# A change to a kernel

A Trainium2 kernel in raw Bass. Each change is traced through the code before it is run; then its result is given, and at the end why.

## The inputs

From the reference program:

~~~python
D_MODEL = 1024
BATCH = 1
SEQ = 256
DEPTH = 2
BRANCH_WIDTH = 512
N_BRANCHES = 3
SWA_Q_HEADS = 8
SWA_KV_HEADS = 2
SWA_GROUP = SWA_Q_HEADS // SWA_KV_HEADS
SWA_HEAD_DIM = BRANCH_WIDTH // SWA_Q_HEADS
WINDOW = 128
N_BUCKETS = 32
MAX_DISTANCE = 128
CONV_CHANNELS = BRANCH_WIDTH
CONV_WIDTH = 31
MLA_HEADS = 8
MLA_Q_RANK = 256
MLA_KV_RANK = 128
MLA_NOPE_DIM = 64
MLA_ROPE_DIM = 32
MLA_V_DIM = BRANCH_WIDTH // MLA_HEADS
ROPE_THETA = 10000.0
Q_BLOCK = 128
D_FF = 4 * D_MODEL
EPS = 1e-6
NEG_INF = -1e30
IN_SPLIT_SIZES = (
    SWA_Q_HEADS * SWA_HEAD_DIM,
    SWA_KV_HEADS * SWA_HEAD_DIM,
    SWA_KV_HEADS * SWA_HEAD_DIM,
    2 * CONV_CHANNELS,
    MLA_Q_RANK,
    MLA_KV_RANK,
    MLA_ROPE_DIM,
    N_BRANCHES * D_MODEL,
)
IN_COLS = sum(IN_SPLIT_SIZES)
IN_SPLIT_POINTS = tuple(sum(IN_SPLIT_SIZES[: i + 1]) for i in range(len(IN_SPLIT_SIZES) - 1))
GRID_W = 64
CTX_LEN = 256
RET_HEADS = 4
RET_DK = 128
RET_DV = 128
RET_CHUNK = 128
NA_HEADS = 8
def setup_inputs(seed=0):
    out = dict(first_inputs(seed))
    for name, value in second_inputs(seed + 1).items():
        if name != "x":
            out[name + "_2"] = value
    return out
def setup_inputs(seed=0):
    import zlib
    import numpy as np
    out = dict(_drawn_inputs(seed))
    spreads = {}
    factors = {'swa_sinks': 7.705,
     'g_q_norm': 8.0,
     'g_kv_norm': 4.817,
     'b_dw': 2.871,
     'b_conv_ln': 5.753,
     'ctx_2': 3.421,
     'b_mod_2': 5.042,
     'ab_log_decay_2': 28.64,
     'ab_rpb_2': 64.0,
     'pool_scale_2': 5.812,
     'moe_b_r1_2': 40.706,
     'moe_b_r2_2': 46.406}
    for name, (base, spread) in spreads.items():
        noise = np.random.default_rng([zlib.crc32(name.encode()), seed]).standard_normal(out[name].shape)
        drawn = base * np.exp(spread * noise) if base else spread * noise
        out[name] = jnp.asarray(drawn.astype(out[name].dtype))
    for name, factor in factors.items():
        out[name] = (out[name] * factor).astype(out[name].dtype)
    return out
~~~

## The kernel

This version passes the check below. Parts that the changes do not touch are left out, as marked.

~~~python
from contextlib import ExitStack
import numpy as np
import concourse.bass as bass
from concourse import mybir
F32 = mybir.dt.float32
F32R = mybir.dt.float32r
I32 = mybir.dt.int32
ALU = mybir.AluOpType
ACT = mybir.ActivationFunctionType
AX = mybir.AxisListType
P = 128
T = 256
# ... lines 13 to 26 left out
EXPERTS, GROUPS, PER_GROUP = 32, 4, 8
# ... lines 28 to 75 left out
SLOTS = 64
MAX_ROUNDS = T // SLOTS
# ... lines 78 to 99 left out
CONST, N_CONST = columns([
    ("ident", P), ("ones", P), ("mask_cur", P), ("mask_prev", P), ("lower", P),
    ("swap64", P), ("fold64", 36), ("before", P), ("slot_no", SLOTS), ("full", MAX_ROUNDS), ("na_mask", GRID), ("rope_freq", 1), ("rope_sign", 1), ("sum4", 2 * MOD_CHUNKS), ("left_f", 2), ("left_b", 2),
# ... lines 103 to 106 left out
def bucket_thresholds():
    n = np.arange(0, 4096)
# ... lines 109 to 112 left out
def shape_constants():
    p = np.arange(P)
    c = np.zeros((P, N_CONST), np.float32)
    def put(name, v):
        a, b = CONST[name]
        c[:, a:b] = v
    put("ident", np.eye(P))
    put("ones", 1.0)
    put("mask_cur", np.where(p[None, :] <= p[:, None], 0.0, NEG))
# ... lines 122 to 128 stand in the diff
    qc, kc = (p % GRID)[:, None], np.arange(GRID)[None, :]
    w0 = np.clip(qc - 8, 0, GRID - 16)
    put("na_mask", np.where((kc >= w0) & (kc < w0 + 16), 0.0, NEG))
    freq = np.exp(np.float32(-np.log(10000.0)) * np.arange(16, dtype=np.float32) / np.float32(16))
    put("rope_freq", freq[p % 16][:, None])
    put("rope_sign", np.where(p % 32 < 16, -1.0, 1.0)[:, None])
    token = p[:, None] + P * np.arange(2)[None, :]
    put("sum4", p[:, None] % 32 == np.arange(2 * MOD_CHUNKS)[None, :])
    put("left_f", T - 1 - token)
    put("left_b", token)
    put("rank4", np.tile(np.arange(GROUPS, 0, -1), 2)[None, :])
    put("rank8", np.tile(np.arange(PER_GROUP, 0, -1), 2)[None, :])
# ... lines 141 to 144 left out
    d = (np.arange(384)[None, :] - P) - p[:, None]
# ... lines 146 to 148 left out
    put2("dec_f", np.arange(T)[None, :] + 1)
    put2("dec_b", T - np.arange(T)[None, :])
    t = np.arange(T)
    inv = np.float32(10000.0) ** (-np.arange(32, dtype=np.float32) / np.float32(32))
# ... lines 153 to 165 left out
class Signals:
# ... lines 167 to 170 left out
    def sem(self, kind):
        if kind not in self.sems:
            self.sems[kind] = self.stack.enter_context(self.nc.semaphore(kind))
        return self.sems[kind]
    def give(self, ins, kind, *key):
        assert self.owner.setdefault(kind, self.engine) == self.engine, f"{kind}: one engine raises a semaphore"
        self.count[kind] = self.count.get(kind, 0) + 1
        if key:
            self.at[(kind, *key)] = (kind, self.count[kind])
        ins.then_inc(self.sem(kind), 1)
        return self.count[kind]
    def note(self, event, kind, value):
        self.at[event] = (kind, value)
    def of(self, *event):
        if self.counted:
            return self.counted[event]
        return self.at.get(event, ("not_counted_yet", 1))
    def wait(self, eng, *event):
        kind, value = self.of(*event)
        eng.wait_ge(self.sem(kind), value)
    def value(self, *event):
        kind, value = self.of(*event)
        assert kind == event[0] or not self.counted, f"{event}: raised as {kind}"
        return value
    def base(self, kind, value=None):
# ... lines 196 to 198 left out
def two_blocks_kernel(nc, stream, experts, tokens, ctx_tokens, params, consts, consts2, positions,
                      na_bias, out, counted):
    stack = ExitStack()
    with stack:
        def sb(name, shape, dt=F32):
            return stack.enter_context(nc.sbuf_tensor(name, shape, dt))
        S = Signals(nc, stack, counted)
        shared = {"ring": [P, RING, CW], "h": [P, KT, T], "scratch": [P, KT, T], "arena": [P, 14464], "smax": [P, 6, 512],
                  "wide": [P, 8192]}
        with ExitStack() as first_names:
            whole = {n: first_names.enter_context(nc.sbuf_tensor(n, v, F32)) for n, v in shared.items()}
        split = {n: sb(f"{n}_split", v, F32R) for n, v in shared.items()}
# ... lines 211 to 216 left out
        smax = whole["smax"]
        stat = sb("stat", [P, 2, 512])
        small = sb("small", [P, 384])
# ... lines 220 to 228 left out
        def cst(name, i=0, n=None):
            a, b = CONST[name]
            return con[:, a + i:(b if n is None else a + i + n)]
        ident, ones = cst("ident"), cst("ones")
# ... lines 233 to 247 left out
        HI = carve(split["arena"], [("up", 2, CW // 2), ("down", 2, CW // 2)])
# ... lines 249 to 251 left out
        B, BS = carve(arena, b_spec), carve(split["arena"], b_spec)
        PL = carve(arena, [("weights", 8, T), ("band", 8, T)])
        PL["rows"] = wide[:, 2048:4096].rearrange("p (a b) -> p a b", a=4)
        gates = wide[:, 0:24 * T].rearrange("p (a b) -> p a b", a=24)
        wbias = wide[:, 24 * T:32 * T].rearrange("p (h a b) -> p h a b", h=HEADS, a=2)
        AB_HIGH = [split["ring"][:, HIGH_SLOT, 2048 * b:2048 * b + 2048] for b in range(2)]
        w2_spec = [("ctx", KT, T), ("ctx_high", KT, T), ("apart", 512), ("decay", RET, 384), ("qd", 8, T)]
        W2, W2S = carve(wide, w2_spec), carve(split["wide"], w2_spec)
# ... lines 260 to 262 left out
        V_HIGH = carve(split["ring"][:, VALUE_SLOT, :], [("h", KT, T), ("y", KT, T)])
        Y_HIGH = V_HIGH.pop("y")
        V_HIGH["ctx"] = W2S["ctx_high"]
        V_LOW = {"h": split["h"], "ctx": W2S["ctx"]}
        m_spec = [("by_token", 2, D), ("gathered", KT, GROUP_OF * SLOTS), ("place", 2, GROUP_OF * SLOTS),
                  ("weighted", 2, GROUP_OF * 2 * SLOTS), ("turned", 2, 512), ("y", 512), ("silu", T), ("hidden", T)]
        M, MS = carve(wide, m_spec), carve(split["wide"], m_spec)
        m2_spec = [("place", 2, GROUP_OF * SLOTS), ("weighted", 2, GROUP_OF * 2 * SLOTS), ("y_low", 512)]
        M2, M2S = (carve(v.rearrange("p a b -> p (a b)"), m2_spec) for v in (scratch, split["scratch"]))
        rows_low = split["smax"][:, 2:6, :]
        slot_weight = small[:, 112:114]
        place_split = [MS["place"], M2S["place"]]
# ... lines 275 to 286 left out
        def load_expert_chunk(eng, S, i, pair, q):
            n = i * EXPERTS * EXPERT_CHUNKS + q
            chunk = experts[bass.ds(pair * PAIR_CHUNKS + n, 1), :, :].rearrange("a p c -> p (a c)")
            at = 0
            for piece in expert_slots[q % EXPERT_RING]:
                c = piece.shape[1]
# ... lines 293 to 299 stand in the diff
        def flat2(v):
            return v.rearrange("p a b -> p (a b)")
        def rounds_of(eng, i):
            S.wait(eng, "rounds", i)
            return eng.value_load(rounds_i[0:1, 0:1], min_val=1, max_val=MAX_ROUNDS)
# ... lines 305 to 326 left out
        def bank_of(*fill):
            kind_bank = S.of("bank", *fill)
# ... lines 329 to 347 left out
        def filled(ins, *fill):
            S.give(ins, "filled", *fill)
# ... lines 350 to 355 left out
        def _(sp):
# ... lines 357 to 365 left out
            def load_experts(i):
# ... lines 367 to 400 left out
                S.wait(sp, "rounds", i)
                more = sp.value_load(rounds_i[0:1, 1:2], min_val=0, max_val=MAX_ROUNDS - 1)
                rounds_more.append(more)
                with sp.If(more > 0):
                    with sp.Fori(0, more) as rnd:
# ... lines 406 to 411 left out
            while n < N_CHUNKS:
# ... lines 413 to 417 left out
                if mlp:
                    kind, done = S.of("mlp_done_base", mlp[0])
# ... lines 420 to 448 left out
        def _(pe):
# ... lines 450 to 455 left out
            def product(dst, terms, first=True):
                for i, (a, b) in enumerate(terms):
                    mm = pe.matmul(dst, a, b, start=(first and i == 0), stop=(i == len(terms) - 1))
                return mm
            def over_features(src, tiles, *fill, halves=1, squares_of=None):
                bank = open_bank(pe, *fill)
                if squares_of:
                    for k in range(0, tiles[0], 2):
                        S.wait(pe, squared_by(squares_of, k // 2), *squares_of, k // 2)
                        for q in range(k, k + 2):
                            mm = pe.matmul(bank[:, 0:T], ones, src(0, q), start=(q == 0), stop=(q == tiles[0] - 1))
                    filled(mm, *fill)
                    return
                for j in range(halves):
                    mm = product(bank[:, j * T:(j + 1) * T], [(ones, src(j, k)) for k in range(tiles[j])])
# ... lines 471 to 478 left out
            def column_pair(src, n, col, *fill):
                w = chunk(n).rearrange("p (k c) -> p k c", k=KT)
                bank = open_bank(pe, *fill)
                for j in range(2):
                    c = (col + j) * P
                    mm = product(bank[:, j * T:(j + 1) * T], [(w[:, k, c:c + P], src[:, k, :]) for k in range(KT)])
                filled(mm, *fill)
            pe.wait_ge(S.sem("consts_landed"), 16)
            def in_pair(l, pair):
# ... lines 488 to 490 left out
                for j in range(2):
                    c = ((pair % 2) * 2 + j) * P
                    if pair == 2 and j == 1:
                        for t in range(2):
                            mm = product(bank[:, T + t * P:T + (t + 1) * P],
# ... lines 496 to 501 left out
                    elif not (pair == 4 and j == 1):
                        mm = product(bank[:, j * T:(j + 1) * T], [(w[:, k, c:c + P], h[:, k, :]) for k in range(KT)])
                filled(mm, "in", l, pair)
                used_with(n, *S.at[("filled", "in", l, pair)])
            def latent_up(l):
# ... lines 507 to 512 left out
                for i in range(2):
                    bank = open_bank(pe, "qn", l, i)
                    for j in range(2):
                        c = (2 * i + j) * P
                        mm = product(bank[:, j * T:(j + 1) * T], [(wq[:, k, c:c + P], cq[:, k, :]) for k in range(2)])
                    filled(mm, "qn", l, i)
                for i in range(2):
                    bank = open_bank(pe, "qp", l, i)
                    for j in range(2):
                        c = 512 + 256 * j + i * P
                        mm = product(bank[:, j * T:(j + 1) * T], [(wq[:, k, c:c + P], cq[:, k, :]) for k in range(2)])
                    filled(mm, "qp", l, i)
                for i in range(2):
                    bank = open_bank(pe, "kn", l, i)
                    for j in range(2):
                        c = (2 * i + j) * P
                        mm = product(bank[:, j * T:(j + 1) * T], [(wkv[:, c:c + P], ckv)])
                    filled(mm, "kn", l, i)
                for t in range(2):
                    bank = open_bank(pe, "vc", l, t)
                    mm = product(bank[:, :], [(ckv[:, t * P:(t + 1) * P], wkv[:, 512:1024])])
                    filled(mm, "vc", l, t)
                used_with(n, *S.at[("filled", "vc", l, 1)])
            def scores(l, u):
# ... lines 537 to 551 left out
                for t, (c0, c1, nk) in enumerate([(0, P, P), (P, 3 * P, T)]):
                    mm = product(bank[:, c0:c1], [(q[:, t * P:(t + 1) * P], k[:, 0:nk]) for q, k in pairs])
                filled(mm, "s", l, u)
            def turn(l, u):
                S.wait(pe, "probs", l, u)
                bank = open_bank(pe, "t", l, u)
                for i in range(3):
                    mm = transposed(bank[:, i * P:(i + 1) * P], smax[:, u % 4, i * P:(i + 1) * P])
# ... lines 560 to 569 left out
            def weigh(l, u):
# ... lines 571 to 575 left out
                pT = smax[:, 4 + u % 2, :]
                product(bank[a:a + HD, 0:P], [(v[:, 0, c:c + HD], pT[:, 0:P])])
                mm = product(bank[a:a + HD, P:T], [(v[:, 0, c:c + HD], pT[:, P:T]), (v[:, 1, c:c + HD], pT[:, T:3 * P])])
# ... lines 579 to 642 left out
                    mm.then_inc(S.sem("filled"), 1)
# ... lines 644 to 692 left out
            def turn_mod(l):
                S.wait(pe, "mod_copied", l)
                S.wait(pe, "x_added", l, "mlp", 2)
                for t in range(4):
                    n = 2 * MOD_CHUNKS
                    mm = pe.matmul(sums[2][:, n * t:n * t + n], A["mod_rows"][:, t * P:(t + 1) * P], cst("sum4"),
                                   start=True, stop=True)
                S.give(mm, "mod_turned", l)
            def block_1(l):
# ... lines 702 to 711 left out
                over_features(lambda j, k: smax[:, 3 + j, k * T:(k + 1) * T], [2, 1], "sum", "latent", l, halves=2)
# ... lines 713 to 755 left out
            def ab_weights(n, half, buf):
                pe.wait_ge(S.sem("ab_low"), S.value("ab_low", n, half))
                lo = split["ring"][:, slot_of(n), 2048 * half:2048 * half + 2048].rearrange("p (k c) -> p k c", k=4)
# ... lines 759 to 772 left out
            def project(name, half, of=("h", "ctx"), then=None):
                n = AB_CHUNK[name]
                hi, lo = ab_weights(n, half, half)
                for out_name, src, rows in ab_fills[name]:
                    if src not in of:
                        continue
                    S.wait(pe, f"{src}_split", half)
                    for i in range(2):
# ... lines 781 to 783 left out
                        mm = (row_half if rows else feature_half)(
# ... lines 785 to 789 left out
                last_name = [v for v in ab_fills[name] if v[1] in of][-1][0]
                if "h" not in of:
# ... lines 792 to 798 left out
            def swapped(which):
                for i in range(2):
                    pe.wait_ge(S.sem("projected"), S.value("projected", which, i))
                    bank = open_side(pe, "swap", which, i)
                    for j in range(2):
                        mm = product(bank[:, j * T:(j + 1) * T], [(cst("swap64"), B[which][:, 2 * i + j, :])])
# ... lines 805 to 820 left out
            for d in range(2):
                bank = open_side(pe, "state", d)
                for hd in range(RET):
                    pe.wait_ge(S.sem("keys_decayed"), S.value("keys_decayed", d, hd))
                    kd = smax[:, (4 * d + hd) % 6, 0:2 * P].rearrange("p (t c) -> p t c", t=2)
                    mm = product(bank[:, hd * P:(hd + 1) * P],
# ... lines 827 to 831 left out
            for hd in range(RET):
# ... lines 833 to 836 left out
                for j in range(2):
                    mm = product(bank[:, j * T:(j + 1) * T], [(B["rk"][:, hd, j * P:(j + 1) * P], B["rq"][:, hd, :])])
                filled(mm, "att", hd)
            project("nk", 0)
            for i in range(2):
                bank = open_side(pe, "ret", i)
                for j in range(2):
# ... lines 844 to 848 left out
                    at = smax[:, 2 + hd, :]
                    mm = product(bank[:, j * T:(j + 1) * T],
# ... lines 851 to 853 left out
            def head_sums(what, src, ready):
                for i in range(2):
                    S.wait(pe, *ready, i)
                    bank = open_side(pe, what, "head", i)
                    for j in range(2):
                        mm = product(bank[:, j * T:(j + 1) * T], [(ones, src(2 * i + j))])
# ... lines 860 to 863 left out
            head_sums("sum2", lambda hd: smax[:, hd // 2, T * (hd % 2):T * (hd % 2) + T], ("squares", "head"))
# ... lines 865 to 867 left out
            def na_scores(u):
# ... lines 869 to 875 left out
                product(bank[:, 0:T], [(q, B["nk"][a:a + HD, hd // 2, :])])
                mm = product(bank[:, T:2 * T], [(q, B["nkc"][a:a + HD, hd // 2, :])])
                filled(mm, "s", "na", u)
            def na_turn(u):
                S.wait(pe, "probs", "na", u)
                bank = open_bank(pe, "t", "na", u)
                for i in range(4):
                    mm = transposed(bank[:, i * P:(i + 1) * P], smax[:, u % 4, i * P:(i + 1) * P])
                filled(mm, "t", "na", u)
            def na_weigh(u):
# ... lines 886 to 888 left out
                pT = smax[:, 4 + u % 2, :]
# ... lines 890 to 895 left out
                mm = product(sums[u // 4 % 2][a:a + HD, q:q + P],
# ... lines 897 to 936 left out
            def layer_norm_sums(i, s):
                bank = open_bank(pe, "sum", "post", i, s)
                for b in range(4):
                    pe.wait_ge(S.sem("added"), S.value("added", i, s, b))
                    for k in (2 * b, 2 * b + 1):
                        mm = pe.matmul(bank[:, 0:T], ones, x[:, k, :], start=(k == 0), stop=(k == KT - 1))
                filled(mm, "sum", "post", i, s)
                bank = open_bank(pe, "sum2", "post", i, s)
                for b in range(4):
                    pe.wait_ge(S.sem("post_squares"), S.value("post_squares", i, s, b))
                    for k in (2 * b, 2 * b + 1):
                        mm = pe.matmul(bank[:, 0:T], ones, scratch[:, k, :], start=(k == 0), stop=(k == KT - 1))
                filled(mm, "sum2", "post", i, s)
            def moe(i):
# ... lines 951 to 958 left out
                def rows(t, half):
                    bank = open_bank(pe, "rows", i, t, half)
                    for k in range(4):
                        mm = transposed(bank[:, k * P:(k + 1) * P], h[:, 4 * half + k, t * P:(t + 1) * P])
                    filled(mm, "rows", i, t, half)
                rows(0, 0)
# ... lines 965 to 968 left out
                for t in range(2):
                    mm = product(bank[:, t * 64:t * 64 + 36], [(stat[0:100, 0, T + t * P:T + (t + 1) * P], cst("fold64")[0:100])])
                filled(mm, "router", i)
                rows(1, 0)
                rows(0, 1)
                rows(1, 1)
# ... lines 975 to 985 stand in the diff
                    ins.then_inc(S.sem(f"moe{i}_{kind}"), 1)
                def landed(pair, q):
                    n = 16 * len(expert_slots[q % EXPERT_RING])
                    raised(f"landed{q % EXPERT_RING}", pair, n * (q // EXPERT_RING + 1), n * (PAIR_CHUNKS // EXPERT_RING))
                def gather(buf, j, bank):
                    for a in range(2):
                        k = 2 * j + a
                        c = (k % 4) * P
                        mm = product(bank[:, a * T:(a + 1) * T],
                                     [(MS["by_token"][:, t, k * P:(k + 1) * P], place_split[buf][:, t, :]) for t in range(2)]
# ... lines 996 to 1008 stand in the diff
                                               expert_tile(q, kk)[:, 512 * half:512 * half + 512], start=(k == 0), stop=(k == KT - 1))
                        give(mm, FREED_BY[c])
                def turn(it, e, buf):
                    raised("hidden", it, e + 1, 4)
                    for j in range(2):
                        transposed(banks[1][:, j * P:(j + 1) * P], M["hidden"][:, j * P:(j + 1) * P])
                    for t in range(2):
                        mm = transposed(banks[1][:, T + t * P:T + (t + 1) * P],
                                        weighted[:, t, 2 * e * SLOTS:2 * (e + 1) * SLOTS])
                    give(mm, "turn_done")
                def down(it, pair, e, buf):
                    raised("turned", it, e + 1, 4)
# ... lines 1021 to 1028 left out
                def spread(before, last=False):
                    for m in range(4):
                        for part in (MS["y"], M2S["y_low"]):
                            for n in (m, m + 4):
                                a, c = 64 * (n // 4), m * P
                                mm = pe.matmul(sums[n // 2][:, (n % 2) * T:(n % 2 + 1) * T], part[a:a + 64, c:c + P],
                                               MS["turned"][a:a + 64, before, T:2 * T], start=False,
# ... lines 1036 to 1038 left out
                def experts_of(it, pair, buf, last=False):
                    for e in range(GROUP_OF):
                        gate_up(it, pair, e, buf)
                        if not last:
                            if e == 0:
                                raised("placed", it, 2, 1)
                            raised("gather_kept", it, 4 + e, 4)
                            gather(1 - buf, e, banks[3])
                        turn(it, e, buf)
                        raised("y_kept", it, e + 1, 4)
                        spread((e + 1) % 2)
                        down(it, pair, e, buf)
                rounds = rounds_of(pe, i)
                with pe.Fori(0, rounds) as rnd:
                    raised("placed", rnd, 1, TURNS)
                    for j in range(4):
                        if j % 2 == 0:
                            pe.wait_ge(S.sem("rows_low"), S.value("rows_low", i, 1, j // 2))
                        gather(0, j, banks[first_banks[j]])
# ... lines 1058 to 1062 left out
                pe.wait_ge(S.sem(f"moe{i}_y_kept"), rounds * EXPERTS + 1)
# ... lines 1064 to 1071 left out
            def pool_rows(g):
                h_pair_ready(pe, 0, 1, g)
                bank = open_bank(pe, "pool_rows", g)
                for t in range(2):
                    mm = product(bank[:, t * T:(t + 1) * T],
                                 [(h[:, 2 * g + k, t * P:(t + 1) * P], w[:, g, k, :]) for k in range(2)])
                filled(mm, "pool_rows", g)
            def pool_band_of(g):
                pe.wait_ge(S.sem("pool_rows_kept"), S.value("pool_rows_kept", g))
                bank = open_bank(pe, "pool", g)
                for j in range(2):
                    for t, (c0, c1) in enumerate(((0, P + 8), (P - 8, T))):
                        mm = pe.matmul(bank[:, j * T + c0:j * T + c1], PL["rows"][:, g, t * T + j * P:t * T + (j + 1) * P],
# ... lines 1085 to 1099 left out
        def _(act):
# ... lines 1101 to 1124 left out
            def softmax_exps(l, u):
                S.wait(act, "row_max", l, u)
                st = u % 4 * 8
                act.activation(smax[:, u % 4, 0:P], smax[:, u % 4, 0:P], ACT.Exp,
                               bias=small[:, 48 + st:49 + st], accum_out=small[:, 50 + st:51 + st])
                ins = act.activation(smax[:, u % 4, P:3 * P], smax[:, u % 4, P:3 * P], ACT.Exp,
# ... lines 1131 to 1137 left out
            def turned(l, u, n):
# ... lines 1139 to 1141 left out
                ins = act.activation(smax[:, 4 + u % 2, 0:n], bank[:, 0:n], ACT.Copy)
# ... lines 1143 to 1153 left out
            def square_x(pair, *tag):
                S.give(act.activation(flat2(scratch[:, 2 * pair:2 * pair + 2, :]), flat2(x[:, 2 * pair:2 * pair + 2, :]), ACT.Square),
# ... lines 1156 to 1160 left out
            def block_1(l):
# ... lines 1162 to 1179 left out
                done(act.activation(smax[:, 3, :], bank[:, :], ACT.Square), "in", l, 3)
                bank = take(act, "in", l, 4)
                act.activation(A["ckv"], bank[:, 0:T], ACT.Copy)
                ins = act.activation(smax[:, 4, 0:T], bank[:, 0:T], ACT.Square)
# ... lines 1184 to 1217 left out
                fb, hb, rb = S.of("mlp_filled_base", l)[1], S.of("mlp_hidden_base", l)[1], S.base("relued")
                db, wb = S.of("mlp_done_base", l)[1], S.base("mlp_high")
# ... lines 1220 to 1225 left out
                        act.wait_ge(S.sem("filled" if part == 0 else "mlp_chunk_done"),
                                    i * 4 + ((fb if part == 0 else db) + j - 1))
# ... lines 1228 to 1234 left out
                        act.wait_ge(S.sem("filled"), i * 4 + (fb + j + 1))
# ... lines 1236 to 1254 left out
                for i in range(4):
                    S.wait(act, "h_whole", l, i)
                    S.give(act.activation(flat2(split["h"][:, 2 * i:2 * i + 2, :]), flat2(scratch[:, 2 * i:2 * i + 2, :]), ACT.Copy),
# ... lines 1258 to 1269 left out
            def stat_glu(j):
                return smax[:, 0, (j % 2) * T:(j % 2 + 1) * T]
# ... lines 1272 to 1279 left out
            def ctx_high():
                for i in range(4):
                    S.wait(act, "ab_ctx_whole", i)
                    S.give(act.activation(flat2(V_HIGH["ctx"][:, 2 * i:2 * i + 2, :]), flat2(W2["ctx"][:, 2 * i:2 * i + 2, :]), ACT.Copy),
# ... lines 1284 to 1375 left out
            def moe(i):
# ... lines 1377 to 1393 left out
                def turn(it, pair, b, last=False):
                    for e in range(GROUP_OF):
                        act.wait_ge(S.sem(f"moe{i}_up_done"), it * 4 + (e + 1))
                        act.activation(M["silu"], banks[0][:, 0:T], ACT.Silu).then_inc(S.sem(f"moe{i}_silued"), 1)
                        act.wait_ge(S.sem(f"moe{i}_turn_done"), it * 4 + (e + 1))
# ... lines 1399 to 1402 left out
                        act.wait_ge(S.sem(f"moe{i}_down_done"), it * 4 + (e + 1))
                        act.wait_ge(S.sem(f"moe{i}_weight_summed"), it * 4 + (e + 1))
# ... lines 1405 to 1409 left out
                S.wait(act, "rounds", i)
                more = act.value_load(rounds_i[0:1, 1:2], min_val=0, max_val=MAX_ROUNDS - 1)
# ... lines 1412 to 1456 left out
        def _(dve):
            S.engine = "vector"
            def link(ins):
                n = S.give(ins, "dve_step")
                dve.wait_ge(S.sem("dve_step"), n)
            def done(ins, *fill):
                read("dve_read", S.give(ins, "dve_read"), *fill)
            def give_link(ins, kind, *key):
                n = S.give(ins, kind, *key)
                dve.wait_ge(S.sem(kind), n)
# ... lines 1467 to 1692 left out
            def block_1(l):
# ... lines 1694 to 1777 left out
                def h_low(pair):
                    S.wait(dve, "h_high", l, pair)
                    v = flat(scratch[:, 2 * pair:2 * pair + 2, :])
                    ins = dve.tensor_tensor(flat(split["scratch"][:, 2 * pair:2 * pair + 2, :]), v,
                                            flat(split["h"][:, 2 * pair:2 * pair + 2, :]).bitcast(F32), ALU.subtract)
# ... lines 1783 to 1791 left out
                def step(i, last=False):
                    for j in range(4):
# ... lines 1794 to 1796 left out
                        v, hi = hid[:, j % 2, :], split["smax"][:, 2 + j % 2, :]
# ... lines 1798 to 1802 left out
                        dve.tensor_tensor(split["smax"][:, 4 + j % 2, :], v, hi.bitcast(F32), ALU.subtract).then_inc(S.sem("mlp_hidden"), 1)
# ... lines 1804 to 1863 left out
            def rotate_heads(which):
                for i in range(2):
# ... lines 1866 to 1869 left out
                    tmp = smax[:, 5, :].rearrange("p (a b) -> p a b", a=2)
# ... lines 1871 to 1874 left out
                    give_link(dve.tensor_tensor(src, src, tmp, ALU.add), "rotated", which, i)
            def decay_keys(units):
                dve.wait_ge(S.sem("decays"), S.value("decays", "key_decays"))
                dve.wait_ge(S.sem("projected"), S.value("projected", "rkc", 1))
                for u in units:
# ... lines 1880 to 1882 left out
                    kd = smax[:, u % 6, 0:2 * P].rearrange("p (t c) -> p t c", t=2)
# ... lines 1884 to 1904 left out
            for hd in range(RET):
                bank = take(dve, "att", hd)
                at = smax[:, 2 + hd, :]
# ... lines 1908 to 1913 left out
            for i in range(2):
# ... lines 1915 to 1920 left out
                S.give(dve.tensor_tensor(smax[:, i, :], v, v, ALU.mult), "squares", "head", i)
            low("nq", 0)
            for i in range(2):
                bank = take(dve, "sum2", "head", i)
                ins = dve.tensor_scalar(smax[:, 2 + i, :], bank[:, :], 1.0 / P, LN_EPS, ALU.mult, ALU.add)
                read("variance", S.give(ins, "variance", "head", i), "sum2", "head", i)
            for i in range(2):
                S.wait(dve, "root", "head", i)
                v, r = flat(o[:, 2 * i:2 * i + 2, :]), smax[:, 2 + i, :]
# ... lines 1930 to 1943 left out
            m = cst("na_mask").unsqueeze(1).to_broadcast([P, 48, GRID])
# ... lines 1945 to 1950 left out
            for u in range(16 + 1):
                if u < 16:
# ... lines 1953 to 1957 left out
                    s = smax[:, u % 4, :]
# ... lines 1959 to 1965 left out
                    link(dve.tensor_reduce(small[:, st:st + 1], s, AX.X, ALU.max))
# ... lines 1967 to 2038 left out
            def one_hot(dst, vals, top, rank, tmp, tmp1, n):
                link(dve.tensor_reduce(top, vals, AX.X, ALU.max))
                link(dve.tensor_tensor(tmp, vals, top.unsqueeze(2).to_broadcast([P, 2, n]), ALU.is_ge))
                link(dve.tensor_tensor(tmp, tmp, rank, ALU.mult))
                link(dve.tensor_reduce(tmp1, tmp, AX.X, ALU.max))
                link(dve.tensor_tensor(dst, tmp, tmp1.unsqueeze(2).to_broadcast([P, 2, n]), ALU.is_equal))
            def route(i):
                r = smax[:, 1, 0:256]
                def piece(a, *dims):
                    v = r[:, a:a + int(np.prod(dims))]
                    return v.rearrange("p (a b) -> p a b", a=dims[0]) if len(dims) == 2 else v
                lg, tmp4, oh4 = piece(0, 2, 36), piece(72, 2, 4), piece(80, 2, 4)
                m4, c4, gate = piece(88, 2), piece(90, 2), piece(92, 2)
# ... lines 2052 to 2057 stand in the diff
                dve.tensor_scalar(MS["turned"][:, 1, T:2 * T], con[:, 0:T], 0.0, None, ALU.mult)
                dve.tensor_scalar(M2S["y_low"], con[:, 0:512], 0.0, None, ALU.mult)
                dve.tensor_scalar(MS["y"], con[:, 0:512], 0.0, None, ALU.mult).then_inc(S.sem(f"moe{i}_y_kept"), 1)
                bank = take(dve, "router", i)
                for t in range(2):
# ... lines 2063 to 2067 left out
                one_hot(oh4, g, m4, cst("rank4").rearrange("p (a b) -> p a b", a=2), tmp4, c4, GROUPS)
# ... lines 2069 to 2074 left out
                link(dve.tensor_reduce(le, prod.rearrange("p t g e -> p t e g"), AX.X, ALU.add))
                rank8 = cst("rank8").rearrange("p (a b) -> p a b", a=2)
                one_hot(oh1, le, m1, rank8, tmp8, c1, PER_GROUP)
                link(dve.scalar_tensor_tensor(out=le, in0=oh1, scalar=-3e38, in1=le, op0=ALU.mult, op1=ALU.add))
                one_hot(oh2, le, m2, rank8, tmp8, c1, PER_GROUP)
                S.give(dve.tensor_tensor(small[:, 8:10], m2, m1, ALU.subtract), "top_shifted", i)
# ... lines 2081 to 2087 stand in the diff
                def keep_low(t, half):
                    dve.wait_ge(S.sem("rows_high"), S.value("rows_high", i, t, half))
                    bank = bank_of("rows", i, t, half)
                    low = dve.tensor_tensor(rows_low[:, 2 * t + half, :], bank[:, :],
                                            MS["by_token"][:, t, 512 * half:512 * half + 512].bitcast(F32), ALU.subtract)
                    read("rows_low", S.give(low, "rows_low", i, t, half), "rows", i, t, half)
                def weights():
                    S.wait(dve, "router_exps", i)
                    link(dve.tensor_reduce(gate, small[:, 0:8].rearrange("p (a b) -> p a b", a=2), AX.X, ALU.add))
# ... lines 2097 to 2104 left out
                    for t in range(2):
                        ins = dve.tensor_tensor(weight_of[:, t, :].rearrange(by_group, g=4),
                                                oh1[:, t].unsqueeze(1).to_broadcast([P, 4, 8]),
                                                oh4[:, t].unsqueeze(2).to_broadcast([P, 4, 8]), ALU.mult)
                    link(ins)
# ... lines 2110 to 2127 stand in the diff
                def place(it, g, buf):
                    four = [P, GROUP_OF, SLOTS]
                    for t in range(2):
                        ranks = rank[:, t, bass.ds(g * 4, 4)].unsqueeze(2).to_broadcast(four)
                        ins = dve.tensor_tensor(place_split[buf][:, t, :].rearrange("p (e s) -> p e s", e=GROUP_OF),
                                                cst("slot_no").unsqueeze(1).to_broadcast(four), ranks, ALU.is_equal)
                    ins.then_inc(S.sem(f"moe{i}_placed"), 1)
                def weigh_places(it, g, buf):
                    dve.wait_ge(S.sem(f"moe{i}_placed"), it + 1)
                    twice = [P, GROUP_OF, 2, SLOTS]
# ... lines 2138 to 2142 left out
                def keep_gathered(it, j, buf, bank):
                    dve.wait_ge(S.sem(f"moe{i}_gather_done"), it * 4 + (j + 1))
                    dve.tensor_copy(flat2(gathered[buf][:, 2 * j:2 * j + 2, :]), bank[:, :])\
                       .then_inc(S.sem(f"moe{i}_gather_kept"), 1)
                def experts_of(it, g, buf, last=False):
                    if not last:
                        place(it + 1, g + 1, 1 - buf)
                    for e in range(GROUP_OF):
                        dve.wait_ge(S.sem(f"moe{i}_silued"), it * 4 + (e + 1))
                        dve.tensor_tensor(M["hidden"], banks[0][:, T:2 * T], M["silu"], ALU.mult)\
                           .then_inc(S.sem(f"moe{i}_hidden"), 1)
                        if not last:
                            keep_gathered(it + 1, e, 1 - buf, banks[3])
                        dve.wait_ge(S.sem(f"moe{i}_weight_summed"), it * 4 + (e + 1))
                        dve.tensor_scalar(MS["turned"][:, e % 2, T:2 * T], banks[1][:, T:2 * T], 0.0, None, ALU.is_gt)
                        dve.wait_ge(S.sem(f"moe{i}_y_high"), it * 4 + (e + 1))
                        dve.scalar_tensor_tensor(out=M2S["y_low"], in0=banks[2][:, :], scalar=slot_weight[:, e % 2:e % 2 + 1],
                                                 in1=MS["y"].bitcast(F32), op0=ALU.mult, op1=ALU.subtract)\
# ... lines 2161 to 2169 stand in the diff
                with dve.Fori(0, rounds) as rnd:
                    for j in range(4):
                        keep_gathered(rnd * TURNS, j, 0, banks[first_banks[j]])
                    weigh_places(rnd * TURNS, 0, 0)
                    with dve.Fori(0, TURNS // 2 - 1) as g:
# ... lines 2175 to 2178 left out
                    dve.tensor_scalar(flat2(rank), flat2(rank), -float(SLOTS), None, ALU.add)\
                       .then_inc(S.sem(f"moe{i}_ranks_left"), 1)
                    dve.wait_ge(S.sem(f"moe{i}_ranks_left"), rnd + 1)
                    place(rnd * TURNS + TURNS, 0, 0)
# ... lines 2183 to 2189 left out
            for g in range(4):
                bank = take(dve, "pool_rows", g)
                read("pool_rows_kept", S.give(dve.tensor_copy(PL["rows"][:, g, :], bank[:, :]), "pool_rows_kept", g), "pool_rows", g)
# ... lines 2193 to 2208 left out
def pack_weights(a):
    out = np.zeros((N_CHUNKS, P, CW), np.float32)
    def put(n, v, at=0):
        v = v.reshape(P, -1)
        out[n, :, at:at + v.shape[1]] = v
    r = np.arange
    for l in range(LAYERS):
# ... lines 2216 to 2234 left out
        put(chunk_of(l, "latent"), q)
        put(chunk_of(l, "latent"), kv[..., :64], 2048)
        put(chunk_of(l, "latent"), kv[..., 64:], 2560)
        for n in range(3):
# ... lines 2239 to 2241 left out
            put(chunk_of(l, "branch", BRANCH_ORDER.index(n)), by_partition(w))
        w = by_partition(a["w_out"][l])
        for half in range(2):
            put(chunk_of(l, "out", half), w[:, :, 512 * half:512 * half + 512])
        up, down = by_partition(a["w_up"][l]), by_partition(a["w_down"][l])
        for c in range(MLP_CHUNKS):
            put(chunk_mlp(l) + c, up[:, :, 256 * c:256 * c + 256])
            put(chunk_mlp(l) + c, down[:, 2 * c:2 * c + 2, :], 2048)
    for i in range(2):
        w = by_partition(a["w_mod_2"][i])
        for c in range(MOD_CHUNKS):
            put(chunk_of(i, "mod", c), w[:, :, 512 * c:512 * c + 512])
    w = by_partition(a["ab_w_in_2"][0])
    first_col = {"rk": 0, "rv": 512, "nk": 1024, "nv": 1536, "rq": 2048, "rg": 2560, "nq": 3072}
    for name, at in first_col.items():
        put(AB_CHUNK[name], w[:, :, at:at + 512])
    w = by_partition(a["ab_w_out_2"][0])
    for half in range(2):
        put(C_ABOUT + half, w[:, :, 512 * half:512 * half + 512])
    put(C_POOL, a["pool_w_2"][0].reshape(4, 2, P, 256).transpose(2, 0, 1, 3))
    put(C_POOL, shape_constants()[2], 2048)
# ... lines 2263 to 2272 left out
def pack_params(a):
    out = np.zeros((P, N_PARAM), np.float32)
    def put(name, v):
        i, j = PARAM[name]
        out[:, i:j] = v
    def cols(v):
        return v.reshape(-1, P).T
    for name, key in (("g_final", "g_final"), ("g_mix", "g_mix"), ("g_mlp", "g_mlp"), ("g_q", "g_q_norm"),
                      ("g_kv", "g_kv_norm"), ("b_dw", "b_dw"), ("g_conv", "g_conv_ln"), ("b_conv", "b_conv_ln"),
                      ("b_mod", "b_mod_2"), ("ln_g", "ln_g_2"), ("ln_b", "ln_b_2"), ("pool_scale", "pool_scale_2")):
        put(name, cols(a[key]))
    put("w_dw", a["w_dw"][:, :, 0, :].reshape(2, TAPS, CT, P).transpose(3, 0, 2, 1).reshape(P, -1))
    cond = np.stack([cols(a["c_2"][0]), cols(a["c_ctx_2"])], axis=2)
    put("cond", cond.reshape(P, -1))
    for name, key in (("sinks", "swa_sinks"), ("rel_bias", "rel_bias"), ("log_decay", "ab_log_decay_2")):
        put(name, a[key].reshape(1, -1))
    put("b_router", np.concatenate([a["moe_b_r1_2"], a["moe_b_r2_2"].reshape(2, 32)], axis=1).reshape(1, -1))
    w = np.concatenate([a["moe_w_r1_2"], a["moe_w_r2_2"].transpose(0, 2, 1, 3).reshape(2, D, 32)], axis=2)
    put("w_router", w.reshape(2, KT, P, 36).transpose(2, 0, 1, 3).reshape(P, -1))
# ... lines 2292 to 2295 left out
        half, qc = p // GRID, p % GRID
# ... lines 2297 to 2316 left out
    ins = {}
    for name, (shape, dtype) in shapes.items():
        ins[name] = nc.dram_tensor(f"in_{name}", shape, mybir.dt.from_np(dtype), kind="ExternalInput").ap()
# ... lines 2320 to 2329 left out
        ins, out = program(nc, shapes)
# ... lines 2331 to 2334 left out
~~~

## The check

Each version is built for the chip and then run in the instruction-level simulator with its race detector on. The run must end, and the outputs must be finite and agree with the reference within bounds. A version can fail by a data race, a semaphore race, a deadlock, NaN or inf, wrong values, a read of memory that it has not written, or a refusal by the build. The simulator fills memory that was never written with NaN and refuses most reads of bytes that still belong to an earlier tile.

## Change 1, to the kernel above

~~~diff
--- before.py
+++ after.py
@@ -122,7 +122,7 @@
     put("mask_prev", np.where(p[None, :] > p[:, None], 0.0, NEG))
     put("lower", p[None, :] <= p[:, None])
     put("before", p[:, None] < p[None, :])
-    put("slot_no", np.arange(SLOTS)[None, :])
+    put("slot_no", 1 + np.arange(SLOTS)[None, :])
     put("full", SLOTS * np.arange(MAX_ROUNDS)[None, :])
     put("fold64", p[:, None] % 64 == np.arange(36)[None, :])
     put("swap64", (p[:, None] + 64) % P == p[None, :])
@@ -293,7 +293,9 @@
                 eng.dma_start(piece, chunk[:, at:at + c]).then_inc(S.sem(f"moe{i}_landed{q % EXPERT_RING}"), 16)
                 at += c
         weight_of = smax[:, 0, 0:64].rearrange("p (t e) -> p t e", t=2)
-        member = smax[:, 0, 64:128].rearrange("p (t e) -> p t e", t=2)
+        member_r = split["smax"][:, 0, 64:128].rearrange("p (t e) -> p t e", t=2)
+        member = member_r.bitcast(F32)
+        counters = split["smax"][:, 0, 192:448]
         rank = smax[:, 0, 128:192].rearrange("p (t e) -> p t e", t=2)
         rounds_i = sb("rounds", [P, 2], I32)
         hid = smax
@@ -975,11 +977,12 @@
                 S.wait(pe, "members", i)
                 S.note(("bank", "rank", i), "bank", 6)
                 bank = sums[2]
-                product(bank[:, 0:32], [(cst("before"), member[:, 0, :])])
-                product(bank[:, 32:64], [(ones, member[:, 0, :]), (cst("before"), member[:, 1, :])])
-                filled(product(bank[:, 64:96], [(ones, member[:, 0, :]), (ones, member[:, 1, :])]), "rank", i)
+                earlier, every = counters[:, 0:P], counters[:, P:2 * P]
+                product(bank[:, 0:32], [(earlier, member_r[:, 0, :])])
+                product(bank[:, 32:64], [(every, member_r[:, 0, :]), (earlier, member_r[:, 1, :])])
+                filled(product(bank[:, 64:96], [(every, member_r[:, 0, :]), (every, member_r[:, 1, :])]), "rank", i)
                 zero_sums("read", "rank", i)
-                first_banks = [S.of("bank", "rows", i, t, half)[1] for half in range(2) for t in range(2)]
+                first_banks = [b for half in range(2) for b in sorted(S.of("bank", "rows", i, t, half)[1] for t in range(2))]
                 def raised(kind, it, add, per_turn):
                     pe.wait_ge(S.sem(f"moe{i}_{kind}"), it * per_turn + add)
                 def give(ins, kind):
@@ -996,13 +999,13 @@
                                      + [(rows_low[:, 2 * t + k // 4, c:c + P], place_split[buf][:, t, :]) for t in range(2)])
                     give(mm, "gather_done")
                 def gate_up(it, pair, e, buf):
-                    if e == 0:
-                        raised("gather_kept", it, 4, 4)
                     for c in range(2):
                         q = 3 * (4 * buf + e) + c
                         landed(pair, q)
                         for kk in range(4):
                             k = 4 * c + kk
+                            if e == 0 and k % 2 == 0:
+                                raised("gather_kept", it, k // 2 + 1, 4)
                             for half in range(2):
                                 mm = pe.matmul(banks[0][64 * half:64 * half + 64, :],
                                                gathered[buf][:, k, e * SLOTS:(e + 1) * SLOTS],
@@ -2052,6 +2055,8 @@
                 le, tmp8, oh1, oh2 = piece(96, 2, 8), piece(112, 2, 8), piece(128, 2, 8), piece(144, 2, 8)
                 m1, m2, c1, w1, w2 = piece(160, 2), piece(162, 2), piece(164, 2), piece(166, 2), piece(168, 2)
                 prod = r[:, 192:256].rearrange("p (t g e) -> p t g e", t=2, g=4)
+                dve.tensor_copy(counters[:, 0:P], cst("before"))
+                dve.tensor_copy(counters[:, P:2 * P], ones)
                 link(dve.memset(stat[32:64, 0, T:2 * T], 0.0))
                 S.wait(dve, "filled", "router_rows", i, 0)
                 S.give(dve.tensor_copy(stat[0:36, 0, T:2 * T], sums[0][0:36, 0:T]), "router_kept0", i)
@@ -2081,7 +2086,7 @@
                 link(dve.tensor_tensor(tmp8, oh1, oh2, ALU.add))
                 by_group = "p (g e) -> p g e"
                 for t in range(2):
-                    ins = dve.tensor_tensor(member[:, t, :].rearrange(by_group, g=4),
+                    ins = dve.tensor_tensor(member_r[:, t, :].rearrange(by_group, g=4),
                                             tmp8[:, t].unsqueeze(1).to_broadcast([P, 4, 8]),
                                             oh4[:, t].unsqueeze(2).to_broadcast([P, 4, 8]), ALU.mult)
                 give_link(ins, "members", i)
@@ -2110,18 +2115,19 @@
                 keep_low(0, 0)
                 keep_low(1, 0)
                 bank = take(dve, "rank", i)
-                dve.scalar_tensor_tensor(out=flat2(rank), in0=bank[:, 0:64], scalar=1.0, in1=flat2(member),
-                                         op0=ALU.add, op1=ALU.mult)
+                ranks = dve.scalar_tensor_tensor(out=flat2(rank), in0=bank[:, 0:64], scalar=1.0, in1=flat2(member),
+                                                 op0=ALU.add, op1=ALU.mult)
+                S.give(ranks, "ranked", i)
                 fullest, more = small[:, 10:11], small[:, 12:14]
                 n = S.give(dve.tensor_reduce(fullest, bank[:, 64:96], AX.X, ALU.max), "dve_read")
                 read("dve_read", n, "rank", i)
                 dve.wait_ge(S.sem("dve_read"), n)
-                link(dve.tensor_scalar(flat2(rank), flat2(rank), -1.0, None, ALU.add))
-                link(dve.tensor_scalar(small[:, 16:16 + MAX_ROUNDS], cst("full"), fullest, None, ALU.is_lt))
-                link(dve.tensor_reduce(more[:, 0:1], small[:, 16:16 + MAX_ROUNDS], AX.X, ALU.add))
-                link(dve.tensor_scalar(more[:, 0:1], more[:, 0:1], 1.0, None, ALU.max))
-                link(dve.tensor_scalar(more[:, 1:2], more[:, 0:1], -1.0, None, ALU.add))
-                give_link(dve.tensor_copy(rounds_i[:, :], more), "rounds", i)
+                over = small[:, 16:16 + MAX_ROUNDS]
+                link(dve.tensor_scalar(over, cst("full"), fullest, None, ALU.is_lt))
+                dve.tensor_reduce(more[:, 0:1], over, AX.X, ALU.add)
+                link(dve.tensor_reduce(more[:, 1:2], over[:, 1:MAX_ROUNDS], AX.X, ALU.add))
+                S.give(dve.tensor_copy(rounds_i[:, :], more), "rounds", i)
+                dve.wait_ge(S.sem("ranked"), S.value("ranked", i))
                 return keep_low, weights
             def moe(i):
                 keep_low, weights = route(i)
@@ -2161,9 +2167,9 @@
                            .then_inc(S.sem(f"moe{i}_y_kept"), 1)
                     if not last:
                         weigh_places(it + 1, g + 1, 1 - buf)
+                first_banks = [b for half in range(2) for b in sorted(S.of("bank", "rows", i, t, half)[1] for t in range(2))]
+                place(0, 0, 0)
                 rounds = rounds_of(dve, i)
-                first_banks = [S.of("bank", "rows", i, t, half)[1] for half in range(2) for t in range(2)]
-                place(0, 0, 0)
                 keep_low(0, 1)
                 keep_low(1, 1)
                 weights()
~~~

### Trace

1. Hunks in order.
- `slot_no` becomes 1..64.
- `member` becomes a bitcast of `member_r` (F32R, smax slot 0, columns 64:128). `counters` is new, at columns 192:448 of slot 0.
- PE: the rank products use `counters` and `member_r` in bank 6. `first_banks` is sorted within each half.
- `gate_up`: one `gather_kept` wait of 4 becomes four waits, at k = 0, 2, 4, 6.
- `route`: two copies fill `counters`, and the members are written through `member_r`.
- Rank: the subtraction of 1 goes, semaphore `ranked` is new, and the round count is formed differently. `rounds` is given without a wait.
- `moe` on DVE: `place(0, 0, 0)` moves ahead of `rounds_of`.

2. Does the numbering still agree? Rank is now `(count + 1) * member`: 0 for a non-member, 1 for the first member, 64 for the 64th. `place` compares with 1..64 by `is_equal`, so non-members match nothing. After round 0, `-float(SLOTS)` makes non-members -64 and the 64th member 0, neither matching, while the 65th becomes 1 and takes the first slot. Rank 256 becomes 64 in round 3, the last slot. The printed use of `slot_no` is only in `place`; lines 2138 to 2142 are left out. The old and new pairings give identical one-hot matrices.

3. Is the round count right? `full` is 0, 64, 128, 192. For fullest = 70, `over` = 1,1,0,0: the sum is 2, and the sum of `over[:, 1:4]` is 1. For fullest = 256 they are 4 and 3. The removed `max 1` matters only at fullest = 0. Two experts are chosen for each of 256 tokens over 32 experts, so the fullest has at least 16 and `over[0]` is 1. `every` is all ones, so every partition, including 0, holds the total.

4. DVE ordering of that count. `is_lt` is linked, so both reductions read landed values. The first reduction has no increment; the second is linked, and the copy reads both columns. The Trainium skill's VectorE page warns that DRAIN does not make a read after write safe, while a semaphore or one intervening op does. The first reduction is followed by the second on the strict FIFO, and the second's completion is waited for. `fullest` is covered by `dve.wait_ge(S.sem("dve_read"), n)`. The ranges 10, 12:14 and 16:20 of `small` are disjoint.

5. Who guards `rank` now? `S.give(ranks, "ranked", i)` is raised by DVE alone, and `S.value("ranked", i)` names the same kind and key. The wait stands before `return keep_low, weights`, ahead of `place(0, 0, 0)`. The dropped wait on `rounds` is replaced for DVE by `S.wait(eng, "rounds", i)` in `rounds_of`; the other engines use their own such waits.

6. Moved `place(0, 0, 0)`: it writes `MS["place"]`. Between the old and new positions stand only DVE's wait on its own `rounds` and a value load, so no guard against another engine is lost. `placed` still reaches 1 before PE's `raised("placed", rnd, 1, TURNS)` passes at rnd = 0.

7. `counters`: bytes, types and writers. Slot 0 holds `weight_of` 0:64, `member` 64:128 and `rank` 128:192, so 192:448 is disjoint and inside 512. `r` is in slot 1 and `rows_low` in slots 2 to 5. DVE writes both 128-column halves through the F32R view before the linked memset, and gives `members` far later with a wait between. PE waits for `members` first. Both matmul operands are F32R, written as F32R by DVE, and hold only 0 or 1, so precision costs nothing. DVE writes of F32R from F32 inputs already occur in `place`. The reader uses `member`, an F32 bitcast of the same view, and `flat2` joins adjacent columns.

8. Does anyone still read slot 0 when `counters` is written, now before any wait in `route`? Printed earlier readers include the attention probabilities (`smax[:, u % 4, ...]`) and head squares. PE reads them before its later `layer_norm_sums` fills, whose results DVE needs before making this block's h. PE's matmuls complete in order, so those reads have ended. For i = 1 the last printed PE reader of `counters` is the rank product of i = 0, which DVE has taken. Lines 1967 to 2038 are left out, so the exact step before `route` is not shown.

9. PSUM in the rank products. The groups at 0:32, 32:64 and 64:96 run one after another, each with its own start. A later start clears bits, not data, and no earlier group is resumed. DVE reads after `filled`; `zero_sums("read", "rank", i)` follows the reduction, which completes after the scalar_tensor_tensor on the same FIFO.

10. `gate_up` data. `keep_gathered` j writes k = 2j and 2j+1. At it = 0 the waits are 1, 2, 3, 4 for k = 0, 2, 4, 6, matching exactly. `c` covers k = 0..3 and 4..7. In round 1, it = 8 and the waits are 33..36; each round raises 4 + 7*4 = 32, so they match. In a middle turn, it = 3, the gathers were kept during turn 2. No wait exceeds the old one, so no cycle is added.

11. `gate_up` banks. The old full wait also protected `banks[0]` if a first gather sits there: PE now writes `banks[0]` after only the first copy-out. `turn` writes `banks[1]` after the k = 6 wait, and by program order `down` and the gather into `banks[3]` come later too. So the question is only whether bank 0 is `first_banks[0]`.

12. The four rows fills are issued (0,0), (1,0), (0,1), (1,1). If the ring has four banks with `router` outside it, they take b, b+1, b+2, b+3 mod 4. Sorted by half: b = 0 gives 0,1,2,3; b = 3 gives 0,3,1,2; b = 1 gives 1,2,0,3; b = 2 gives 2,3,0,1. The first two are safe and the last two would race DVE's read of bank 0. The allocator and much of the preceding fill count are left out, as are lines 965 to 968, so b cannot be computed. The sort moves bank 0 to the front only for b = 3, where the unsorted order was 3,0,1,2; it fits that start and has no use for b = 0 or 2. Between the two rows groups the printed fills are 4 rows, 2 norm, 8 pool and 2 norm, 16 in all if they run in that order.

13. Is the sort itself safe? PE and DVE use the same expression, so the pairs match. Sorting stays within a half, and PE waits for `rows_low` of (i, 1, half) before j = 0 and j = 2, so both banks of the half have been emptied. In later rounds `placed` is raised by DVE after its last reads of banks 0 to 2, and DVE has waited for ACT's `y_high`. In the counting pass `of` returns four bank numbers, which sort and index legally.

14. Weighing. Numbering, counts, types and DVE links close. The riskiest access is the first `gate_up` matmul into `banks[0]`, closed by `raised("gather_kept", it, k // 2 + 1, 4)` together with `sorted(...)` if bank 0 leads the first half, as the sort suggests. A data race there is the main alternative, followed by an unseen slot 0 reader. The forecast is a pass.

Verdict before the run: it passes the check (chance of passing: 77 in 100).

### Result

The version passed the check. It also gave the right result on a Trainium2 chip.

## Why change 1 passed

A near version read memory that it had not written, or went out of bounds:

~~~text
RuntimeError: Attempt to read data for sbuf tensor smax (id: 10) accessed memory that's potentially conflicting with
  - smax_split (line 204, 
~~~

From that version to this one:

~~~diff
--- before.py
+++ after.py
@@ -295,5 +295,5 @@
         weight_of = smax[:, 0, 0:64].rearrange("p (t e) -> p t e", t=2)
         member_r = split["smax"][:, 0, 64:128].rearrange("p (t e) -> p t e", t=2)
-        member = smax[:, 0, 64:128].rearrange("p (t e) -> p t e", t=2)
+        member = member_r.bitcast(F32)
         counters = split["smax"][:, 0, 192:448]
         rank = smax[:, 0, 128:192].rearrange("p (t e) -> p t e", t=2)
@@ -983,5 +983,5 @@
                 filled(product(bank[:, 64:96], [(every, member_r[:, 0, :]), (every, member_r[:, 1, :])]), "rank", i)
                 zero_sums("read", "rank", i)
-                first_banks = [S.of("bank", "rows", i, t, half)[1] for half in range(2) for t in range(2)]
+                first_banks = [b for half in range(2) for b in sorted(S.of("bank", "rows", i, t, half)[1] for t in range(2))]
                 def raised(kind, it, add, per_turn):
                     pe.wait_ge(S.sem(f"moe{i}_{kind}"), it * per_turn + add)
@@ -2168,5 +2168,5 @@
                     if not last:
                         weigh_places(it + 1, g + 1, 1 - buf)
-                first_banks = [S.of("bank", "rows", i, t, half)[1] for half in range(2) for t in range(2)]
+                first_banks = [b for half in range(2) for b in sorted(S.of("bank", "rows", i, t, half)[1] for t in range(2))]
                 place(0, 0, 0)
                 rounds = rounds_of(dve, i)
~~~

The easiest place to break was the second name for the member bytes. DVE now writes the members through `member_r`, a view of `split["smax"]`, yet `flat2(member)` feeds the rank instruction as plain F32. `member = member_r.bitcast(F32)` keeps that read under the tensor that was written.

The near version had `member = smax[:, 0, 64:128]`. The simulator stopped on a read of `smax` that potentially conflicts with `smax_split`; likely the read is `in1=flat2(member)`, though the message does not name the instruction. The message, together with the line that differs, fits this rule: most reads of bytes last written under one overlapping tensor name are refused under the other. The bytes and their width are the same, so this is a rule of the checker; the near version on a chip is not run.

The same pair of versions also differs in `sorted(...)`. `gate_up` now starts writing `banks[0]` after `raised("gather_kept", it, k // 2 + 1, 4)` passes at k = 0, that is after one copy-out. This is safe when bank 0 is the first of `first_banks`. If the unsorted order is 3, 0, 1, 2, as step 12 infers, it would leave bank 0 to the second copy. The near version's message says nothing of this, so the unsorted order with the correct `member` is not run. The allocator is left out, so the actual order is not printed.

The trace in hindsight. Step 7 closed the fault that the near version shows, in one sentence: `member` is "an F32 bitcast of the same view". The closing step ranked the bank question as riskier, which no run of its own supports.

Step 8 rested on left-out lines for the last use of slot 0, and step 12 inferred the starting bank from the purpose of the sort, which is a guess. Its lists recount correctly: b = 3 gives 0, 3, 1, 2 and b = 1 gives 1, 2, 0, 3.

The simulator pass means that no race on bank 0 or slot 0 was reported there. It does not print b. The separately stated chip result shows a right result for this version only.

To carry over. When a write moves to another tensor that overlaps the same bytes, check that every later read uses a view of that same tensor. When one full wait is split into partial waits, check which bank the first partial wait really frees.
